# A change to a kernel

A Trainium2 kernel in raw Bass for eight cores. Each change is traced through the code before it is run; then its result is given, and at the end why.

## The inputs

From the reference program:

~~~python
D_MODEL = 1024
BATCH = 1
SEQ = 2048
DEPTH = 1
CHUNK = 64
Q_BLOCK = 128
EPS = 1e-6
FOX_HEADS = 8
FOX_HD = 64
FOX_W = FOX_HEADS * FOX_HD
MLA_HEADS = 8
MLA_NOPE = 64
MLA_ROPE = 32
MLA_V = 64
Q_LORA = 256
KV_LORA = 128
ROPE_THETA = 10000.0
MLA_W = MLA_HEADS * MLA_V
MIX_W = FOX_W + MLA_W
IN_SIZES = (FOX_W, FOX_W, FOX_W, FOX_HEADS, Q_LORA, KV_LORA, MLA_ROPE)
IN_COLS = int(sum(IN_SIZES))
IN_SPLITS = [int(s) for s in np.cumsum(IN_SIZES)[:-1]]
D_FF = 4 * D_MODEL
kernel_name = "hymba_fox_mla_sqrelu_block"
_drawn_inputs = setup_inputs
def setup_inputs(seed: int = 0) -> dict:
    key = jax.random.key(seed)
    ks = jax.random.split(key, 16)
    L = DEPTH
    def w(k, shape, fan_in):
        return jax.random.normal(k, shape, jnp.float32) * fan_in ** -0.5
    def gain(k, shape):
        return 1.0 + 0.05 * jax.random.normal(k, shape, jnp.float32)
    return {
        "x": jax.random.normal(ks[0], (BATCH, SEQ, D_MODEL), jnp.float32),
        "g_mix": gain(ks[1], (L, D_MODEL)),
        "w_in": w(ks[2], (L, D_MODEL, IN_COLS), D_MODEL),
        "b_f": 3.0 + 0.5 * jax.random.normal(ks[3], (L, FOX_HEADS), jnp.float32),
        "g_q": gain(ks[4], (L, Q_LORA)),
        "w_q_up": w(ks[5], (L, Q_LORA, MLA_HEADS * (MLA_NOPE + MLA_ROPE)), Q_LORA),
        "g_kv": gain(ks[6], (L, KV_LORA)),
        "w_kv_up": w(ks[7], (L, KV_LORA, MLA_HEADS * (MLA_NOPE + MLA_V)), KV_LORA),
        "w_o": w(ks[8], (L, MIX_W, D_MODEL), MIX_W),
        "g_mlp": gain(ks[9], (L, D_MODEL)),
        "w_ff1": w(ks[10], (L, D_MODEL, D_FF), D_MODEL),
        "w_ff2": w(ks[11], (L, D_FF, D_MODEL), D_FF),
        "g_final": gain(ks[12], (D_MODEL,)),
    }
def setup_inputs(seed=0):
    import zlib
    import numpy as np
    out = dict(_drawn_inputs(seed))
    spreads = {}
    factors = {'g_mix': 2.825, 'g_q': 8.0, 'g_kv': 8.0, 'g_mlp': 4.827}
    for name, (base, spread) in spreads.items():
        noise = np.random.default_rng([zlib.crc32(name.encode()), seed]).standard_normal(out[name].shape)
        drawn = base * np.exp(spread * noise) if base else spread * noise
        out[name] = __import__('jax').numpy.asarray(drawn.astype(out[name].dtype))
    for name, factor in factors.items():
        out[name] = (out[name] * factor).astype(out[name].dtype)
    return out
~~~

## The kernel

This version passes the check below. Parts that the changes do not touch are left out, as marked.

~~~python
from contextlib import ExitStack
import numpy as np
import concourse.bass as bass
from concourse import mybir
F32 = mybir.dt.float32
F32R = mybir.dt.float32r
BF16 = mybir.dt.bfloat16
ALU = mybir.AluOpType
ACT = mybir.ActivationFunctionType
AX_X = mybir.AxisListType.X
CORES = 8
P = 128
SEQ, D_MODEL, D_FF = 2048, 1024, 4096
HEADS, HD = 8, 64
ROPE = 32
MLA_K = HD + ROPE
CHUNK = 64
EPS = 1e-6
ROPE_THETA = 10000.0
Q_LORA, KV_LORA = 256, 128
KC = D_MODEL // P
OWN = SEQ // CORES
BT = 256
BLOCKS = 1 + SEQ // BT
# ... lines 25 to 32 left out
W_K, W_V = W_HEADS + KV_LORA, W_HEADS + MISC
# ... lines 34 to 57 left out
def project(nc, io, keep, feat, v_dram, aug, fixed):
    with ExitStack() as ctx:
# ... lines 60 to 62 left out
        XC = KC // QTR
# ... lines 64 to 75 left out
        Q_SLOTS, Q_RAW = 3, 2
# ... lines 77 to 80 left out
        square, lanes = sb("square", [P, 2, XC, BT]), sb("lanes", [P, 2, XC, BT])
        rstd, rstd_t = sb("rstd", [P, 2, BT]), sb("rstd_t", [P, BLOCKS, 2])
        var, dev = sb("var", [P, 2, BT]), sb("dev", [P, 2, BT])
        root, rough = sb("root", [P, BT]), sb("rough", [P, BT])
        lat_raw, lat_sq = sb("lat_raw", [P, 2, BT]), sb("lat_sq", [P, 2, BT])
        lat_n = sb("lat_n", [P, BT])
        ql_raw = keep["absorb_raw"][:, :, :].rearrange("p a b -> p (a b)").rearrange("p (i c) -> p i c", i=2)
        ql_sq = sb("ql_sq", [P, 2, BT])
        pack = sb("pack", [P, 2, PACK])
        kr_a, kr_b = sb("kr_a", [P, 2, ROPE]), sb("kr_b", [P, 2, ROPE])
        trig = sb("trig", [P, 2, 2, 2 * ROPE])
# ... lines 92 to 97 left out
        ident, trig_q = keep["ident"], keep["trig_q"]
        banks = [keep["psum"][:, i, :].rearrange("p (a c) -> p a c", a=2) for i in range(8)]
        lat_ps, sum_ps = banks[2], banks[7]
# ... lines 101 to 107 stand in the diff
        x_landed = [sem(f"x_landed{i}") for i in range(QTR)]
        w_landed = [sem(f"w_landed{i}") for i in range(RAW)]
        wq_landed = [sem(f"wq_landed{i}") for i in range(Q_RAW)]
        trig_landed = [sem(f"trig_landed{i}") for i in range(2)]
        x_high, x_ready, squared, summed = sem("x_high"), sem("x_ready"), sem("squared"), sem("summed")
        w_high, w_ready = sem("w_high"), sem("w_ready")
        wq_high, wq_ready = sem("wq_high"), sem("wq_ready")
        plain_done, plain_high = sem("plain_done"), sem("plain_high")
        absorb_high, absorb_split = sem("absorb_high"), sem("absorb_split")
        nq, absorb = absorb_places(keep)
        q_chunk_done, k_done, lat_done, v_done = sem("q_chunk_done"), sem("k_done"), sem("lat_done"), sem("v_done")
        sums_done, var_done, dev_done = sem("sums_done"), sem("var_done"), sem("dev_done")
        rstd_t_done, lat_in, k_read, v_read, q_read = (sem("rstd_t_done"), sem("lat_in"), sem("k_read"),
                                                       sem("v_read"), sem("q_read"))
        lat_squared, q_lat_squared = sem("lat_squared"), sem("q_lat_squared")
# ... lines 123 to 125 left out
        q_split, absorb_landed = sem("q_split"), sem("absorb_landed")
        up_landed, up_high, up_ready = sem("up_landed"), sem("up_high"), sem("up_ready")
        rope_done, rope_in, rope_added = sem("rope_done"), sem("rope_in"), sem("rope_added")
        k_high, k_low = sem("k_high"), sem("k_low")
# ... lines 130 to 132 left out
        PLACE = {n: i for i, n in enumerate([1, 2, 0, *range(3, BLOCKS)])}
        QUARTERS = [(n, q) for q in range(QTR) for n in (1, 2)] + [(n, q) for n in (0, *range(3, BLOCKS)) for q in range(QTR)]
        XI = {x: i for i, x in enumerate(QUARTERS)}
        RINGED = [x for x in QUARTERS if x[1] > 0]
# ... lines 137 to 146 stand in the diff
            return (wk_hi, wk_lo, i, W_K) if i < KC else (wv_hi, wv_lo, i - KC, W_V)
        def rope_raw(r):
            first = 4 * (r // 2) + r % 2
            return keep["q_raw"][2 * ROPE:3 * ROPE, first:first + 3:2, :]
        with nc.Block() as block:
            @block.sync
            def _(sp):
# ... lines 154 to 161 left out
                def load_w(i):
                    if i >= RAW:
                        sp.wait_ge(w_ready, i - RAW + 1)
                    src, width = (io["w_k"][i], W_K) if i < KC else (io["w_v"][i - KC], W_V)
                    sp.dma_start(w_raw[:, i % RAW, 0:width], src).then_inc(w_landed[i % RAW], 16)
                def load_wq(i):
                    if i >= Q_RAW:
                        sp.wait_ge(wq_ready, i - Q_RAW + 1)
                    sp.dma_start(wq_raw[:, i % Q_RAW, :], io["w_q"][i]).then_inc(wq_landed[i % Q_RAW], 16)
# ... lines 171 to 180 left out
                def store_keys(n, b):
                    sp.wait_ge(k_low, 2 * (n - 1) + b + 1)
# ... lines 183 to 185 left out
                def store_values(n, t):
                    sp.wait_ge(v_read, 2 * (n - 1) + t + 1)
                    sp.dma_start(v_dram[:, :, 2 * (n - 1) + t, :].rearrange("h p d -> p h d"),
                                 v_stage[t].rearrange("p g c -> p (g c)").rearrange("p (h d) -> p h d", h=HEADS)
                                 ).then_inc(v_stored[t], 16)
# ... lines 191 to 203 left out
                for q in range(QTR):
                    load_x(0, q)
                load_wq(0)
# ... lines 207 to 225 stand in the diff
                    if n + 1 < BLOCKS:
                        for q in range(QTR):
                            load_x(n + 1, q)
                    else:
# ... lines 230 to 232 left out
                        sp.wait_ge(q_split, 1)
                        sp.dma_start(keep["absorb_raw"][:, :, :], io["w_absorb"]).then_inc(absorb_landed, 16)
# ... lines 235 to 243 left out
                sp.wait_ge(absorb_landed, 16)
                for b in range(2):
                    sp.wait_ge(k_stored[b], 32 * (BLOCKS - 1))
                    sp.wait_ge(v_stored[b], 16 * (BLOCKS - 1))
                    sp.wait_ge(gate_stored[b], 16 * (BLOCKS - 1))
            @block.gpsimd
            def _(pool):
                def add(out, a, b):
                    return nc.gpsimd.tensor_tensor(out, a, b, ALU.add)
                def add_squares(n, q):
# ... lines 254 to 257 left out
                    if q > 1:
                        pool.wait_ge(summed, ADDED[n, q - 1])
                    add(lane, lane, square[:, RING[n, q] % 2]).then_inc(summed, 1)
                    if q == QTR - 1:
                        pool.wait_ge(summed, ADDED[n, q])
                        add(lane[:, 0, :], lane[:, 0, :], lane[:, 1, :]).then_inc(summed, 1)
                def low_keys(n, b):
                    pool.wait_ge(k_high, 2 * (n - 1) + b + 1)
                    nc.gpsimd.tensor_tensor(k_stage[:, b, 1].bitcast(F32R), k_stage[:, b, 1], k_stage[:, b, 0],
                                            ALU.subtract).then_inc(k_low, 1)
# ... lines 268 to 277 left out
                for n in range(3, BLOCKS):
                    if n > 3:
                        low_keys(n - 1, 1)
                    if n + 1 < BLOCKS:
                        for q in range(QTR):
                            add_squares(n + 1, q)
                    else:
                        pool.wait_ge(up_high, 1)
# ... lines 286 to 303 stand in the diff
                    i, place = XI[n, q], PLACE[n]
                    act.wait_ge(x_landed[i % QTR], 16 * (i // QTR + 1))
                    if n in (0, 3):
# ... lines 307 to 311 left out
                    nc.scalar.activation(act_hi[:, place % 2, cols(q, XC), :], x_sb[:, i % QTR, :, :], ACT.Copy
                                         ).then_inc(x_high, 1)
                    if q == 0:
                        if place >= 2:
                            before = ("x", [1, 2, 0, *range(3, BLOCKS)][place - 2])
                            act.wait_ge(sums_done, ORDER[before] + 1)
                        dst = lanes[:, place % 2]
                    else:
                        ring = RING[n, q]
                        if ring >= 2:
                            act.wait_ge(summed, ADDED[RINGED[ring - 2]])
                        dst = square[:, ring % 2]
                    nc.scalar.activation(dst, x_sb[:, i % QTR, :, :], ACT.Square).then_inc(squared, 1)
                def high_weight(i):
# ... lines 326 to 328 left out
                    hi, _, c, width = w_place(i)
                    nc.scalar.activation(hi[:, c, :], w_raw[:, i % RAW, 0:width], ACT.Identity, scale=gains[:, c:c + 1]
                                         ).then_inc(w_high, 1)
                def high_query_weight(c):
                    act.wait_ge(wq_landed[c % Q_RAW], 16 * (c // Q_RAW + 1))
                    if c >= Q_SLOTS:
                        act.wait_ge(q_chunk_done, c - Q_SLOTS + 1)
# ... lines 336 to 344 stand in the diff
                        act.wait_ge(sums_done, ORDER["lat", n - 2] + 1)
                    nc.scalar.activation(lat_sq[:, n % 2, :], lat_raw[:, n % 2, :], ACT.Square).then_inc(lat_squared, 1)
                def values(n, t):
                    act.wait_ge(v_done, 2 * (n - 1) + t + 1)
                    act.wait_ge(rstd_t_done, n)
                    if n > 1:
                        act.wait_ge(v_stored[t], 16 * (n - 1))
                        act.wait_ge(turned, n - 1)
                    else:
                        act.wait_ge(w_ready, 2 * KC)
                    scale = rstd_t[:, n, t:t + 1]
                    nc.scalar.activation(pack[:, t, GATE0:PACK], v_ps[t][:, 0, HALF // 2:HALF // 2 + MISC], ACT.Identity,
                                         scale=scale)
                    nc.scalar.activation(v_stage[t], v_ps[t][:, :, 0:HALF // 2], ACT.Identity, scale=scale).then_inc(v_read, 1)
                def high_keys(n, b):
                    act.wait_ge(k_read, 2 * (n - 1) + b + 1)
                    nc.scalar.activation(k_stage[:, b, 0].bitcast(F32R), k_stage[:, b, 1], ACT.Copy).then_inc(k_high, 1)
                def gates(n):
                    if n == 1:
                        act.wait_ge(const_landed, 16 * 7)
                    act.wait_ge(turned, n)
                    nc.scalar.activation(keep["krs"][0:GATE0, cols(n - 1, BT)], turn_ps[0:GATE0, :], ACT.Copy)
                    if n > 1:
                        act.wait_ge(gate_done, n - 1)
                    steps = ((gate_z, turn_ps[rows, :], ACT.Identity, 1.0, bias[rows, :]),
                             (gate_e, gate_z[rows, :], ACT.Abs, 1.0, 0.0),
                             (gate_e, gate_e[rows, :], ACT.Exp, -1.0, 0.0),
                             (gate_l, gate_e[rows, :], ACT.Ln, 1.0, 1.0))
                    for k, (dst, src, func, scale, add) in enumerate(steps):
                        op = nc.scalar.activation(dst[rows, :], src, func, scale=scale, bias=add)
                        if k == 0:
                            op.then_inc(turn_read, 1)
                            act.wait_ge(turn_read, n)
                        elif k < 3:
                            op.then_inc(gate_step, 1)
                            act.wait_ge(gate_step, 2 * (n - 1) + k)
                        else:
                            op.then_inc(gate_log, 1)
                for kind, *which in FIRST_LOADS:
# ... lines 384 to 423 stand in the diff
                            high(n + 1, q)
                    else:
# ... lines 426 to 448 stand in the diff
                nc.vector.memset(ones[:, :], 1.0)
                nc.vector.memset(carry[:, :], 0.0).then_inc(consts_set, 1)
                def low(n, q):
# ... lines 452 to 454 left out
                    nc.vector.tensor_tensor(act_lo[:, place % 2, cols(q, XC), :], x_sb[:, i % QTR, :, :], hi, ALU.subtract
                                            ).then_inc(x_ready, 1)
                def low_weight(i):
                    dve.wait_ge(w_high, i + 1)
                    hi, lo, c, width = w_place(i)
                    nc.vector.scalar_tensor_tensor(lo[:, c, :], w_raw[:, i % RAW, 0:width], gains[:, c:c + 1],
                                                   hi[:, c, :].bitcast(F32), ALU.mult, ALU.subtract).then_inc(w_ready, 1)
                def low_query_weight(c):
                    dve.wait_ge(wq_high, c + 1)
                    nc.vector.scalar_tensor_tensor(wq[1][c % Q_SLOTS], wq_raw[:, c % Q_RAW, :], gains[:, c:c + 1],
                                                   wq[0][c % Q_SLOTS].bitcast(F32), ALU.mult, ALU.subtract).then_inc(wq_ready, 1)
                def variance(norm):
                    kind, _ = norm
# ... lines 468 to 480 stand in the diff
                    link(nc.vector.tensor_tensor(out, root[:, :], rough[:, :], ALU.mult))
                def norm_tokens(n):
                    inverse(("x", n), rstd[:, PLACE[n] % 2, :])
                def by_token(n):
                    if n == 1:
                        dve.wait_ge(const_landed, 16 * 7)
                    for t in range(2):
                        op = nc.vector.tensor_tensor_reduce(junk[:, :], rstd[:, PLACE[n] % 2, cols(t, P)], ident[:, :], 1.0,
                                                            0.0, ALU.mult, ALU.max, rstd_t[:, n, t:t + 1])
                        if t == 0:
                            link(op)
                        else:
# ... lines 493 to 499 stand in the diff
                    nc.vector.tensor_tensor(lat_raw[:, n % 2, :], src, rstd[:, PLACE[n] % 2, :], ALU.mult).then_inc(lat_in, 1)
                def rotary_key(n):
                    dve.wait_ge(v_read, 2 * n)
                    dve.wait_ge(trig_landed[n % 2], 16 * ((n + 1) // 2))
                    raw, angle, half = pack[:, :, TURNED:PACK], trig[:, n % 2, :, :], ROPE // 2
                    hi, lo, again = (pack[:, :, cols(k, ROPE)] for k in range(3))
                    nc.vector.tensor_tensor(kr_a[:, :, :], raw, angle[:, :, 0:ROPE], ALU.mult)
                    nc.vector.tensor_tensor(kr_b[:, :, 0:half], raw[:, :, half:], angle[:, :, ROPE:ROPE + half], ALU.mult)
                    link(nc.vector.tensor_tensor(kr_b[:, :, half:], raw[:, :, 0:half], angle[:, :, ROPE + half:], ALU.mult))
                    link(nc.vector.tensor_tensor(kr_a[:, :, :], kr_a[:, :, :], kr_b[:, :, :], ALU.add))
                    link(nc.vector.tensor_copy(hi.bitcast(F32R), kr_a[:, :, :]))
                    nc.vector.tensor_copy(again, hi)
                    nc.vector.tensor_tensor(lo, kr_a[:, :, :], hi, ALU.subtract).then_inc(roped, 1)
                    dve.wait_ge(roped, n)
                def read_keys(n, b):
# ... lines 515 to 519 left out
                    nc.vector.tensor_tensor(k_stage[:, b, 1], k_ps(n, b)[:, :, :], wide(rstd[:, PLACE[n] % 2, :], 2),
                                            ALU.mult).then_inc(k_read, 1)
                def rotate(r):
                    b, odd = divmod(r, 2)
                    if odd == 0:
                        dve.wait_ge(rope_done, b + 1)
                    if r >= 2:
                        dve.wait_ge(rope_added, r - 1)
                    for k, out in enumerate((rope_raw(r), square[2 * ROPE:3 * ROPE, r % 2])):
                        src = rope_ps[b][odd * 2 * ROPE + k * ROPE:odd * 2 * ROPE + (k + 1) * ROPE, :, :]
                        last = nc.vector.scalar_tensor_tensor(out, src, MLA_K ** -0.5, wide(trig_q[cols(k, ROPE), :], 2),
                                                              ALU.mult, ALU.mult)
                    last.then_inc(rope_in, 1)
                def read_queries():
# ... lines 534 to 536 left out
                    nc.vector.tensor_tensor(ql_raw[:, :, :], q_ps[2][:, :, :], wide(r, 2), ALU.mult).then_inc(q_read, 1)
                    for b in range(2):
                        for odd in range(2):
                            heads = slice(4 * b + odd, 4 * b + odd + 3, 2)
                            nc.vector.scalar_tensor_tensor(q_raw[0:HD, heads, :], q_ps[b][cols(odd, HD), :, :], HD ** -0.5,
                                                           wide(r[0:HD], 2), ALU.mult, ALU.mult).then_inc(q_read, 1)
# ... lines 543 to 548 left out
                def norm_query():
# ... lines 550 to 554 left out
                    nc.vector.tensor_tensor(lo[:, :, :], ql_raw[:, :, :], hi[:, :, :].bitcast(F32), ALU.subtract
                                            ).then_inc(q_split, 1)
                    dve.wait_ge(q_split, 1)
                def gate_sums(n):
                    dve.wait_ge(gate_log, n)
                    if n > 2:
                        dve.wait_ge(gate_stored[n % 2], 32 * ((n - 1) // 2))
                    link(nc.vector.scalar_tensor_tensor(gate_l[rows, :], gate_z[rows, :], 0.0, gate_l[rows, :], ALU.min,
                                                        ALU.subtract))
                    link(nc.vector.tensor_tensor_scan(gate_c[rows, :], gate_l[rows, :], gate_l[rows, :], carry[rows, 0:1],
                                                      ALU.add, ALU.bypass))
                    nc.vector.tensor_copy(carry[rows, :], gate_c[rows, BT - 1:BT])
                    link(nc.vector.tensor_copy(gate_hi[rows, n % 2, :], gate_c[rows, :]))
                    nc.vector.tensor_tensor(gate_lo[rows, n % 2, :], gate_c[rows, :], gate_hi[rows, n % 2, :].bitcast(F32),
# ... lines 569 to 611 stand in the diff
                variance(("x", 3))
                norm_tokens(3)
                by_token(3)
                for n in range(3, BLOCKS):
                    if n > 3:
                        read_keys(n - 1, 1)
                    read_latent(n)
# ... lines 619 to 642 stand in the diff
                                                   nq[0][:, cols(b, 2), :].bitcast(F32), ALU.mult, ALU.subtract)
            @block.tensor
            def _(pe):
# ... lines 646 to 667 left out
                def query_up(out, m):
                    for i in range(2):
                        op = product(out, [w[:, i, cols(m, P)] for w in up],
                                     [q[:, i, :] for q in (keep["ql_hi"], keep["ql_lo"])], i == 0, i == 1)
                    return op
                def sum_over(norm, parts):
                    i = ORDER[norm]
                    if i > 0:
                        pe.wait_ge(var_done, i)
# ... lines 677 to 679 left out
                def sums(n):
                    pe.wait_ge(summed, TOTALED[n])
                    sum_over(("x", n), [lanes[:, PLACE[n] % 2, 0, :]])
                def latent_sums(n):
                    pe.wait_ge(lat_squared, n)
                    sum_over(("lat", n), [lat_sq[:, n % 2, :]])
                def turn(n):
                    pe.wait_ge(roped, n)
                    pe.wait_ge(lat_in, max(n, 2))
                    if n > 1:
                        pe.wait_ge(turn_read, n - 1)
# ... lines 691 to 697 stand in the diff
                        pe.wait_ge(k_read, 2)
                    if n == 3 and t == 0:
                        pe.wait_ge(q_read, 1)
# ... lines 701 to 716 stand in the diff
                            if c == KC - 1 and m % 2 == 1:
                                last.then_inc(k_done, 1)
# ... lines 719 to 737 stand in the diff
                        last = product(q_ps[m // 2][:, m % 2, :], [w[c % Q_SLOTS][:, cols(m, P)] for w in wq], acts(0, c),
                                       c == 0 and m % 2 == 0, c == KC - 1, True)
                    last.then_inc(q_chunk_done, 1)
                sums(3)
                for n in range(3, BLOCKS):
                    pe.wait_ge(x_ready, XI[n, QTR - 1] + 1)
                    pe.wait_ge(lat_in, n - 1)
                    pe.wait_ge(turn_read, n - 1)
                    for c in range(KC):
# ... lines 747 to 757 stand in the diff
                        pe.wait_ge(k_read, 2 * (n - 2) + b + 1)
                        for m in (2 * b, 2 * b + 1):
                            for c in range(KC):
                                last = k_part(n, m, c)
                        last.then_inc(k_done, 1)
                        if b == 0:
# ... lines 764 to 779 stand in the diff
def absorb_places(keep):
    w_nq, w_abs = HEADS // 2 * OWN, HEADS // 2 * P
# ... lines 782 to 784 left out
def fox(nc, io, keep, feat, v_dram, aug, fixed):
    with ExitStack() as ctx:
# ... lines 787 to 799 left out
        sums = q_raw[:, 4:8, :]
# ... lines 801 to 813 left out
        nq, absorb = absorb_places(keep)
# ... lines 815 to 829 left out
        before = [("max", 0, k) for k in range(6)] + [("row", 0, 0)]
# ... lines 831 to 854 left out
        rope_raw = q_raw[2 * ROPE:3 * ROPE, :, :]
# ... lines 856 to 862 left out
        with nc.Block() as block:
# ... lines 864 to 894 left out
            def _(pool):
# ... lines 896 to 902 left out
                nc.gpsimd.tensor_tensor(qb[0:HD, heads, :], q_raw[0:HD, heads, :], qa[0:HD, heads, :].bitcast(F32),
                                        ALU.subtract).then_inc(q_ready, 1)
                pool.wait_ge(q_ready, 2)
                rest = qr[2 * ROPE:3 * ROPE, heads, :]
                nc.gpsimd.tensor_copy(rest, rope_raw[:, heads, :]).then_inc(qr_step, 1)
                pool.wait_ge(qr_step, 2)
                nc.gpsimd.tensor_tensor(rest, rope_raw[:, heads, :], rest.bitcast(F32), ALU.subtract).then_inc(qr_ready, 1)
                pool.wait_ge(qr_ready, 2)
            @block.scalar
            def _(act):
                def repeat_keys(h):
                    act.wait_ge(k_landed[h % 2], 32 * (h // 2 + 1))
                    nc.scalar.activation(kb[0:HD, h % 2, :], ka[0:HD, h % 2, :].bitcast(F32), ACT.Copy).then_inc(kb_ready, 1)
# ... lines 916 to 934 left out
                def turn_queries(half):
                    act.wait_ge(q_high, half + 1)
                    heads = cols(half, GROUP)
                    nc.scalar.activation(qb[HD:P, heads, :], qa[0:HD, heads, :].bitcast(F32), ACT.Copy).then_inc(q_turned, 1)
# ... lines 939 to 945 left out
                nc.scalar.activation(by_parity(qabs_hi, 0), absorbed(0), ACT.Copy).then_inc(abs_high, 1)
# ... lines 947 to 949 left out
                nc.scalar.activation(by_parity(qabs_hi, 1), absorbed(1), ACT.Copy).then_inc(abs_high, 1)
# ... lines 951 to 967 left out
            def _(dve):
                link = Chain(dve, dve_step)
                def low_absorbed(g):
                    dve.wait_ge(abs_high, g + 1)
                    nc.vector.tensor_tensor(by_parity(qabs_lo, g), absorbed(g), by_parity(qabs_hi, g).bitcast(F32),
                                            ALU.subtract).then_inc(abs_ready, 1)
                def rotary_rest(half):
                    heads = cols(half, GROUP)
                    rest = qr[2 * ROPE:3 * ROPE, heads, :]
                    nc.vector.tensor_copy(rest, rope_raw[:, heads, :]).then_inc(qr_step, 1)
                    dve.wait_ge(qr_step, half + 1)
                    nc.vector.tensor_tensor(rest, rope_raw[:, heads, :], rest.bitcast(F32), ALU.subtract).then_inc(qr_ready, 1)
                def split_queries(half):
# ... lines 981 to 983 left out
                    nc.vector.tensor_tensor(qb[0:HD, heads, :], q_raw[0:HD, heads, :], qa[0:HD, heads, :].bitcast(F32),
                                            ALU.subtract).then_inc(q_ready, 1)
                def read(x):
                    kind, h, k = x
# ... lines 988 to 1039 left out
            def _(pe):
# ... lines 1041 to 1044 left out
                def score_chunk(x):
                    kind, h, k = x
# ... lines 1047 to 1152 left out
def latent(nc, io, keep, o_hi, o_lo):
    with ExitStack() as ctx:
# ... lines 1155 to 1179 left out
        cleared, added, summed = sem("cleared"), sem("added"), sem("summed")
# ... lines 1181 to 1189 left out
        with nc.Block() as block:
# ... lines 1191 to 1197 left out
            def _(pool):
# ... lines 1199 to 1202 left out
                nc.gpsimd.tensor_tensor(o_lo[:, 0:4, :], keep["q_raw"][:, 0:4, :], o_hi[:, 0:4, :].bitcast(F32),
                                        ALU.subtract).then_inc(fox_ready, 1)
            @block.scalar
            def _(act):
# ... lines 1207 to 1215 left out
                def copy_output(g, t):
# ... lines 1217 to 1219 left out
                    nc.scalar.activation(o_sb[:, t, :], o_ps[:, t, :], ACT.Copy).then_inc(copied, 1)
# ... lines 1221 to 1223 left out
                nc.scalar.activation(wv[0][:, :, :], wv_raw[:, :, :], ACT.Copy).then_inc(wv_high, 1)
                for i in range(NU):
# ... lines 1226 to 1228 left out
                    if i == FOX_AT - 2:
                        act.wait_ge(fox_normed, 1)
                        nc.scalar.activation(o_hi[:, 0:4, :], keep["q_raw"][:, 0:4, :], ACT.Copy).then_inc(fox_high, 1)
                    if i in SPLIT_AT:
                        k = SPLIT_AT.index(i)
                        act.wait_ge(weights_landed, 16 * W_RAW)
                        nc.scalar.activation(w_hi[:, k // 2, cols(k % 2, HALF)], keep["w_raw"][:, k // 2, cols(k % 2, HALF)],
                                             ACT.Copy).then_inc(w_high, 1)
# ... lines 1237 to 1239 left out
            def _(dve):
                link = Chain(dve, dve_step)
# ... lines 1242 to 1260 left out
                def norm(g, t, k):
# ... lines 1262 to 1336 left out
def finish(nc, io, keep, o_hi, o_lo, out):
    with ExitStack() as ctx:
# ... lines 1339 to 1381 left out
        normed, up_done, up_high, up_ready = sem("normed"), sem("up_done"), sem("up_high"), sem("up_ready")
# ... lines 1383 to 1385 left out
        summed, factor_done, y_done, final_in, dev_in, dev_done = (
            sem("summed"), sem("factor_done"), sem("y_done"), sem("final_in"), sem("dev_in"), sem("dev_done"))
# ... lines 1388 to 1393 left out
        with nc.Block() as block:
# ... lines 1395 to 1485 left out
            def _(dve):
                link = Chain(dve, dve_step)
                def low_weight(i):
                    dve.wait_ge(w_high, i + 1 - W_SPLIT)
                    nc.vector.tensor_tensor(w_lo[i % RING], raw[:, i % RAW, :], w_hi[i % RING].bitcast(F32),
                                            ALU.subtract).then_inc(w_ready, 1)
# ... lines 1492 to 1565 left out
                def last_inverse(t):
                    var, dev, r, a = (small[:, k, t:t + 1] for k in (VAR2, DEV2, ROOT2, ROUGH2))
# ... lines 1568 to 1675 left out
        keep = {"psum": kept.enter_context(nc.psum_tensor("psum", [P, 8, HALF], F32))}
# ... lines 1677 to 1741 left out
def kernel(**inputs):
# ... lines 1743 to 1781 left out
    for core in range(CORES):
# ... lines 1783 to 1785 left out
    io = {k: nc.dram_tensor(k, v.shape, mybir.dt.from_np(v.dtype), kind="ExternalInput").ap() for k, v in maps[0].items()}
# ... lines 1787 to 1790 left out
    for core in range(CORES):
        out[core::CORES] = results[core]["out"]
    return out[None]
~~~

## The check

Each version is built for the chip and then run in the instruction-level simulator with its race detector on. The run must end, and the outputs must be finite and agree with the reference within bounds. A version can fail by a data race, a semaphore race, a deadlock, NaN or inf, wrong values, a read of memory that it has not written, or a refusal by the build. The simulator fills memory that was never written with NaN and refuses most reads of bytes that still belong to an earlier tile. The race detector takes semaphore waits and drains, with what follows from them, as order. Queue order serves between TensorE's matmuls and transposes, except in the row-tile case below; on another engine it does not order a compute instruction's write after an earlier compute instruction's read, whatever the distance. It also counts as data races, when nothing orders them, two engines on one PSUM bank and 32-partition quadrant, reads included; two matmuls from different row tiles of one tiling mode into one bank and quadrant; and two Pool instructions in which different Q7 cores both read or both write the same 16 partitions, the cores being counted from each operand's start partition. A wait on an engine's compute instruction covers its earlier compute instructions. Most reads of SBUF or PSUM bytes last written under another tensor's name are refused, padding included.

## Change 1, to the kernel above

~~~diff
--- before.py
+++ after.py
@@ -101,7 +101,7 @@
         turn_ps = lat_ps[0:TURNED, 1, :]
         v_ps = [keep["psum"][:, 3 + 2 * t:5 + 2 * t, :] for t in range(2)]
         q_ps = [banks[0], banks[1], banks[3]]
-        rope_ps, plain_ps = (banks[3], banks[5]), (banks[4], banks[6])
+        rope_ps, plain_ps = (banks[3], banks[4]), (banks[5], banks[6])
         def k_ps(n, b):
             return banks[5 + b] if n == 1 else banks[b]
         gains_landed, const_landed, consts_set = sem("gains_landed"), sem("const_landed"), sem("consts_set")
@@ -137,10 +137,14 @@
         RING = {x: i for i, x in enumerate(RINGED)}
         ADDED = {x: i + 1 + sum(q == QTR - 1 for _, q in RINGED[:i]) for x, i in RING.items()}
         TOTALED = {n: ADDED[n, QTR - 1] + 1 for n in PLACE}
-        NORMS = [("x", 1), ("x", 2), ("lat", 1), ("lat", 2), ("x", 0), ("x", 3), ("q", 0), ("lat", 3)]
-        for n in range(4, BLOCKS):
-            NORMS += [("x", n), ("lat", n)]
+        QUERY_NORM = 5
+        NORMS = [("x", 1), ("x", 2), ("lat", 1), ("lat", 2), ("x", 0)]
+        for n in range(3, BLOCKS):
+            NORMS += [("x", n)] + [("q", 0)] * (n == QUERY_NORM) + [("lat", n)]
         ORDER = {norm: i for i, norm in enumerate(NORMS)}
+        DEVIATIONS = [("x", 1), ("x", 2), ("lat", 1), ("lat", 2), ("x", 0), ("x", 3)]
+        for n in range(3, BLOCKS):
+            DEVIATIONS += [("q", 0)] * (n == QUERY_NORM) + [("lat", n)] + [("x", n + 1)] * (n + 1 < BLOCKS)
         FIRST_LOADS = [x for c in range(KC) for x in (("x", *QUARTERS[c]), ("w", c))]
         rows = slice(GATE0, GATE0 + HEADS)
         def w_place(i):
@@ -207,19 +211,20 @@
                 load_wq(1)
                 for b in range(2):
                     store_keys(1, b)
+                store_values(1, 0)
                 load_wq(2)
-                store_values(1, 0)
                 load_wq(3)
                 store_values(1, 1)
                 for q in range(QTR):
                     load_x(3, q)
+                load_wq(4)
+                store_values(2, 0)
                 for b in range(2):
                     store_keys(2, b)
-                load_wq(4)
-                for t in range(2):
-                    store_values(2, t)
+                store_values(2, 1)
+                load_wq(5)
                 store_gates(1)
-                for i in range(5, KC):
+                for i in range(6, KC):
                     load_wq(i)
                 for n in range(3, BLOCKS):
                     load_trig(n)
@@ -286,18 +291,20 @@
                         nc.gpsimd.tensor_tensor(up_lo_flat, keep["work_raw"][:, :], up_hi_flat.bitcast(F32), ALU.subtract
                                                 ).then_inc(up_ready, 1)
                     low_keys(n, 0)
+                pool.wait_ge(k_low, 2 * (BLOCKS - 1) - 1)
+                for r in range(4):
+                    pool.wait_ge(rope_in, r + 1)
+                    if r >= 2:
+                        pool.wait_ge(rope_added, r - 1)
+                    out = rope_raw(r)
+                    nc.gpsimd.tensor_tensor(out, out, square[2 * ROPE:3 * ROPE, r % 2], ALU.add).then_inc(rope_added, 1)
+                pool.wait_ge(rope_added, 4)
                 low_keys(BLOCKS - 1, 1)
                 pool.wait_ge(k_low, 2 * (BLOCKS - 1))
-                for r in range(4):
-                    if r == 2:
-                        pool.wait_ge(rope_added, 2)
-                        pool.wait_ge(absorb_high, 1)
-                        nc.gpsimd.tensor_tensor(absorb[1], keep["absorb_raw"][:, :, :], absorb[0].bitcast(F32), ALU.subtract
-                                                ).then_inc(absorb_split, 1)
-                        pool.wait_ge(absorb_split, 1)
-                    pool.wait_ge(rope_in, r + 1)
-                    out = rope_raw(r)
-                    nc.gpsimd.tensor_tensor(out, out, square[2 * ROPE:3 * ROPE, r % 2], ALU.add).then_inc(rope_added, 1)
+                pool.wait_ge(absorb_high, 1)
+                nc.gpsimd.tensor_tensor(absorb[1], keep["absorb_raw"][:, :, :], absorb[0].bitcast(F32), ALU.subtract
+                                        ).then_inc(absorb_split, 1)
+                pool.wait_ge(absorb_split, 1)
             @block.scalar
             def _(act):
                 def high(n, q):
@@ -336,9 +343,9 @@
                     nc.scalar.activation(wq[0][c % Q_SLOTS], wq_raw[:, c % Q_RAW, :], ACT.Identity, scale=gains[:, c:c + 1]
                                          ).then_inc(wq_high, 1)
                 def deviation(norm):
-                    i = ORDER[norm]
-                    act.wait_ge(var_done, i + 1)
-                    nc.scalar.activation(dev[:, i % 2, :], var[:, i % 2, :], ACT.Sqrt).then_inc(dev_done, 1)
+                    act.wait_ge(var_done, ORDER[norm] + 1)
+                    kind = int(norm[0] != "x")
+                    nc.scalar.activation(dev[:, kind, :], var[:, kind, :], ACT.Sqrt).then_inc(dev_done, 1)
                 def latent_square(n):
                     act.wait_ge(lat_in, n)
                     if n > 2:
@@ -384,40 +391,40 @@
                     (high if kind == "x" else high_weight)(*which)
                 for i in range(KC, 2 * KC):
                     high_weight(i)
-                deviation(("x", 1))
+                    if i == KC + 2:
+                        deviation(("x", 1))
                 deviation(("x", 2))
-                for n in (1, 2):
-                    latent_square(n)
                 high_query_weight(0)
                 high_query_weight(1)
                 for b in range(2):
                     high_keys(1, b)
-                high_query_weight(2)
+                for n in (1, 2):
+                    latent_square(n)
                 for t in range(2):
                     values(1, t)
                 for q in range(QTR):
                     high(0, q)
-                deviation(("lat", 1))
+                    if q == 1:
+                        deviation(("lat", 1))
+                high_query_weight(2)
                 for b in range(2):
                     high_keys(2, b)
                 values(2, 0)
                 gates(1)
+                values(2, 1)
                 deviation(("lat", 2))
-                deviation(("x", 0))
-                values(2, 1)
                 for q in range(QTR):
                     high_query_weight(Q_SLOTS + q)
                     high(3, q)
+                    if q == 1:
+                        deviation(("x", 0))
                 for c in range(Q_SLOTS + QTR, KC):
                     high_query_weight(c)
+                gates(2)
+                deviation(("x", 3))
                 for n in range(3, BLOCKS):
                     if n > 3:
                         high_keys(n - 1, 1)
-                    else:
-                        gates(2)
-                        deviation(("x", 3))
-                        act.wait_ge(q_read, 1)
-                        nc.scalar.activation(ql_sq[:, :, :], ql_raw[:, :, :], ACT.Square).then_inc(q_lat_squared, 1)
                     latent_square(n)
                     if n + 1 < BLOCKS:
                         for q in range(QTR):
@@ -426,23 +433,26 @@
                         act.wait_ge(up_landed, 16)
                         act.wait_ge(k_done, 2 * (n - 1))
                         nc.scalar.activation(up_hi_flat, keep["work_raw"][:, :], ACT.Copy).then_inc(up_high, 1)
-                    if n == 3:
+                    if n == QUERY_NORM - 1:
+                        act.wait_ge(q_read, 1)
+                        nc.scalar.activation(ql_sq[:, :, :], ql_raw[:, :, :], ACT.Square).then_inc(q_lat_squared, 1)
+                    values(n, 0)
+                    if n == QUERY_NORM:
                         deviation(("q", 0))
-                    for t in range(2):
-                        values(n, t)
-                    deviation(("lat", n))
+                    values(n, 1)
                     high_keys(n, 0)
                     gates(n)
+                    deviation(("lat", n))
                     if n + 1 < BLOCKS:
                         deviation(("x", n + 1))
                 high_keys(BLOCKS - 1, 1)
                 act.wait_ge(k_done, 2 * (BLOCKS - 1))
-                act.wait_ge(absorb_landed, 16)
-                nc.scalar.activation(absorb[0], keep["absorb_raw"][:, :, :], ACT.Copy).then_inc(absorb_high, 1)
                 for b in range(2):
                     act.wait_ge(plain_done, b + 1)
                     nc.scalar.activation(nq[0][:, cols(b, 2), :], plain_ps[b][:, :, :], ACT.Copy, scale=MLA_K ** -0.5
                                          ).then_inc(plain_high, 1)
+                act.wait_ge(absorb_landed, 16)
+                nc.scalar.activation(absorb[0], keep["absorb_raw"][:, :, :], ACT.Copy).then_inc(absorb_high, 1)
             @block.vector
             def _(dve):
                 link = Chain(dve, dve_step)
@@ -468,13 +478,13 @@
                     i = ORDER[norm]
                     dve.wait_ge(sums_done, i + 1)
                     width = {"x": D_MODEL, "lat": KV_LORA, "q": Q_LORA}[kind]
-                    nc.vector.tensor_scalar(var[:, i % 2, :], sum_ps[:, i % 2, :], 1.0 / width, EPS, ALU.mult, ALU.add
-                                            ).then_inc(var_done, 1)
+                    nc.vector.tensor_scalar(var[:, int(kind != "x"), :], sum_ps[:, i % 2, :], 1.0 / width, EPS, ALU.mult,
+                                            ALU.add).then_inc(var_done, 1)
                 def inverse(norm, out):
-                    i = ORDER[norm]
-                    dve.wait_ge(dev_done, i + 1)
-                    v = var[:, i % 2, :]
-                    link(nc.vector.reciprocal(root[:, :], dev[:, i % 2, :]))
+                    kind = int(norm[0] != "x")
+                    dve.wait_ge(dev_done, DEVIATIONS.index(norm) + 1)
+                    v = var[:, kind, :]
+                    link(nc.vector.reciprocal(root[:, :], dev[:, kind, :]))
                     link(nc.vector.tensor_tensor(rough[:, :], root[:, :], root[:, :], ALU.mult))
                     link(nc.vector.tensor_tensor(rough[:, :], rough[:, :], v, ALU.mult))
                     link(nc.vector.tensor_scalar(rough[:, :], rough[:, :], -0.5, 1.5, ALU.mult, ALU.add))
@@ -493,7 +503,7 @@
                             op.then_inc(rstd_t_done, 1)
                             dve.wait_ge(rstd_t_done, n)
                 def read_latent(n):
-                    dve.wait_ge(lat_done, n)
+                    dve.wait_ge(lat_done, max(n, 2))
                     if n > 2:
                         dve.wait_ge(lat_squared, n - 2)
                     src = lat_ps[:, int(n == 2), :]
@@ -569,43 +579,50 @@
                                             ALU.subtract).then_inc(gate_done, 1)
                     dve.wait_ge(gate_done, n)
                 def norm_of_latent(n):
-                    variance(("lat", n))
                     inverse(("lat", n), lat_n[:, :])
                     norm_latent(n)
                 dve.wait_ge(consts_set, 1)
                 dve.wait_ge(gains_landed, 16)
                 for kind, *which in FIRST_LOADS:
                     (low if kind == "x" else low_weight)(*which)
-                for i in range(KC, 2 * KC):
+                for i in range(KC, KC + 3):
                     low_weight(i)
                 variance(("x", 1))
-                variance(("x", 2))
+                for i in range(KC + 3, KC + 5):
+                    low_weight(i)
                 norm_tokens(1)
                 by_token(1)
-                read_latent(1)
+                for i in range(KC + 5, 2 * KC):
+                    low_weight(i)
+                variance(("x", 2))
                 for b in range(2):
                     read_keys(1, b)
                 norm_tokens(2)
                 by_token(2)
-                read_latent(2)
-                for c in range(Q_SLOTS):
+                for n in (1, 2):
+                    read_latent(n)
+                for c in range(2):
                     low_query_weight(c)
                 for b in range(2):
                     read_keys(2, b)
                 for q in range(QTR):
                     low(0, q)
+                    if q == 1:
+                        variance(("lat", 1))
+                low_query_weight(2)
                 rotary_key(1)
                 norm_of_latent(1)
-                norm_of_latent(2)
+                variance(("lat", 2))
                 gate_sums(1)
-                variance(("x", 0))
-                norm_tokens(0)
-                rotary_key(2)
                 for q in range(QTR):
                     low_query_weight(Q_SLOTS + q)
                     low(3, q)
+                    if q == 0:
+                        rotary_key(2)
+                        variance(("x", 0))
                 for c in range(Q_SLOTS + QTR, KC):
                     low_query_weight(c)
+                norm_tokens(0)
                 read_queries()
                 dve.wait_ge(q_chunk_done, KC)
                 nc.vector.memset(keep["krs"][GATE0:P, :].bitcast(F32), 1.0)
@@ -619,24 +636,29 @@
                     if n + 1 < BLOCKS:
                         for q in range(QTR):
                             low(n + 1, q)
-                    gate_sums(n - 1)
-                    if n == 3:
+                    norm_of_latent(n - 1)
+                    if n == QUERY_NORM:
                         variance(("q", 0))
                         inverse(("q", 0), lat_n[:, :])
                         norm_query()
+                    gate_sums(n - 1)
                     rotary_key(n)
-                    norm_of_latent(n)
+                    variance(("lat", n))
+                    if n + 1 == BLOCKS:
+                        dve.wait_ge(summed, TOTALED[n])
+                        for r in range(2):
+                            rotate(r)
                     read_keys(n, 0)
                     if n + 1 < BLOCKS:
                         variance(("x", n + 1))
                         norm_tokens(n + 1)
                         by_token(n + 1)
                 n = BLOCKS - 1
+                for r in range(2, 4):
+                    rotate(r)
+                norm_of_latent(n)
                 gate_sums(n)
                 read_keys(n, 1)
-                dve.wait_ge(summed, TOTALED[n])
-                for r in range(4):
-                    rotate(r)
                 for b in range(2):
                     dve.wait_ge(plain_high, b + 1)
                     nc.vector.scalar_tensor_tensor(nq[1][:, cols(b, 2), :], plain_ps[b][:, :, :], MLA_K ** -0.5,
@@ -691,7 +713,7 @@
                     for t in range(2):
                         op = nc.tensor.transpose(turn_ps[:, cols(t, P)], pack[:, t, 0:TURNED], ident[:, :])
                     op.then_inc(turned, 1)
-                def values(n, t, between=None):
+                def values(n, t):
                     if n > 1:
                         pe.wait_ge(v_read, 2 * (n - 2) + t + 1)
                     if n == 1 and t == 1:
@@ -701,16 +723,27 @@
                     for c in range(KC):
                         if n == 1 and t == 0:
                             pe.wait_ge(w_ready, KC + c + 1)
-                        if c == KC // 2 and between is not None:
-                            sums(between)
                         last = v_part(n, t, c)
                     last.then_inc(v_done, 1)
+                def queries_up():
+                    pe.wait_ge(up_ready, 1)
+                    pe.wait_ge(q_split, 1)
+                    pe.wait_ge(v_read, 2 * (BLOCKS - 1) - 1)
+                    for t in range(2):
+                        for m in (2 * t, 2 * t + 1):
+                            last = query_up(rope_ps[t][:, m % 2, :], 4 + m)
+                        last.then_inc(rope_done, 1)
+                    pe.wait_ge(v_read, 2 * (BLOCKS - 1))
+                    for m in range(4):
+                        last = query_up(plain_ps[m // 2][:, m % 2, :], m)
+                        if m % 2 == 1:
+                            last.then_inc(plain_done, 1)
                 pe.wait_ge(consts_set, 1)
                 for c in range(KC):
                     pe.wait_ge(w_ready, c + 1)
                     pe.wait_ge(x_ready, XI[2, c // XC] + 1)
-                    if c == KC - 1:
-                        sums(1)
+                    if c >= KC - 2:
+                        sums(c - (KC - 3))
                     for n in (1, 2):
                         for m in range(4):
                             last = k_part(n, m, c, True)
@@ -719,19 +752,20 @@
                         last = lat_part(n, c, True)
                         if c == KC - 1:
                             last.then_inc(lat_done, 1)
-                sums(2)
                 values(1, 0)
                 values(1, 1)
                 latent_sums(1)
                 values(2, 0)
                 turn(1)
                 latent_sums(2)
-                values(2, 1, between=0)
+                values(2, 1)
                 pe.wait_ge(k_read, 4)
                 pe.wait_ge(v_read, 3)
                 for c in range(KC):
                     pe.wait_ge(wq_ready, c + 1)
                     pe.wait_ge(x_ready, XI[0, c // XC] + 1)
+                    if c == 2:
+                        sums(0)
                     if c == KC // 2:
                         turn(2)
                     for m in range(W_Q // P):
@@ -747,11 +781,13 @@
                         last = lat_part(n, c)
                     last.then_inc(lat_done, 1)
                     values(n, 0)
-                    if n == 3:
+                    if n == QUERY_NORM:
                         pe.wait_ge(q_lat_squared, 1)
                         sum_over(("q", 0), [ql_sq[:, i, :] for i in range(2)])
                     values(n, 1)
                     latent_sums(n)
+                    if n + 1 == BLOCKS:
+                        queries_up()
                     for b in range(2):
                         if n == 3:
                             pe.wait_ge(q_read, 5)
@@ -764,16 +800,6 @@
                             turn(n)
                             if n + 1 < BLOCKS:
                                 sums(n + 1)
-                pe.wait_ge(up_ready, 1)
-                pe.wait_ge(v_read, 2 * (BLOCKS - 1))
-                for t in range(2):
-                    for m in (2 * t, 2 * t + 1):
-                        last = query_up(rope_ps[t][:, m % 2, :], 4 + m)
-                    last.then_inc(rope_done, 1)
-                for m in range(4):
-                    last = query_up(plain_ps[m // 2][:, m % 2, :], m)
-                    if m % 2 == 1:
-                        last.then_inc(plain_done, 1)
 UNIT = 4
 UNITS = KT // UNIT
 MAX_CHUNKS = [(1, 0, None), (1, 1, None), (1, 2, 0), (1, 3, HALF), (0, 0, 0), (0, 1, HALF)]
~~~

### Trace

1. Hunks in order.
   - `rope_ps` becomes banks 3,4 and `plain_ps` becomes banks 5,6.
   - `NORMS` moves the query norm to block 5, and `DEVIATIONS` is new.
   - SP reorders the `load_wq` and store calls.
   - Pool does the four rope adds before `low_keys(8,1)`, and the absorb split last.
   - ACT `deviation` indexes `var`/`dev` by kind, and its calls move. `ql_sq` moves to n=4, and absorb goes after the plain reads.
   - DVE: `variance`/`inverse` are by kind, `read_latent` waits `max(n, 2)`, low weights are split, `norm_of_latent` is deferred by one block, and rotates 0,1 come before `read_keys(8,0)`.
   - PE: `sums(1)` and `sums(2)` fall inside the first loop, `sums(0)` at c=2, and `queries_up` before block 8's keys.

2. Do the sum orders agree? `NORMS` is x1,x2,lat1,lat2,x0,x3,lat3,x4,lat4,x5,q,lat5,x6... In PE code, `c >= KC - 2` gives `sums(6-5=1)` and `sums(7-5=2)`, then latent 1, latent 2, `sums(0)`, `sums(3)`. The loop gives lat3,x4,lat4,x5, then q between the two values of n=5, then lat5,x6. DVE `variance` runs in the same sequence. The last trip n=8 has lat8 and no x9. All three agree.

3. Does ACT match `DEVIATIONS`? ACT runs x1 (i=KC+2), x2, lat1, lat2, x0 (after `high(3,1)`), x3, then lat3,x4,lat4,x5,q,lat5,x6. The list for n=5 is q,lat5,x6. `dev_done` is therefore counted correctly, although it differs from `NORMS` in construction.

4. Can a kind slot be overwritten early? `variance(("x", 2))` writes `var[:,0]` after `norm_tokens(1)`, whose linked operations have finished. `variance(x0)` follows `norm_tokens(2)`, and `variance(x3)` follows `norm_tokens(0)`. For slot 1, lat2 follows `norm_of_latent(1)`, and lat3 follows `norm_of_latent(2)` in trip 3. In trip 5 the order is `norm_of_latent(4)`, q variance and inverse, then lat5. ACT writes `dev[kind]` only after `var_done` of that norm, which DVE raises after its old reads. DVE's own read of `var` follows `dev_done`, which implies `var_done`. The slots hold.

5. First phase: does `sums(2)` at c=7 block? It needs `var_done>=1`. DVE `variance(x1)` stands after `low_weight(KC+2)`, which needs `w_high` KC+3. ACT issues that before `deviation(x1)`. SP's weight loads wait only on `w_ready`. PE at c=6 has already issued `sums(1)`. No cycle arises, and bank 7 alternates PE and DVE by `sums_done`/`var_done`.

6. `read_latent(1)` reads bank 2 while PE might still write latent 2 there. `dve.wait_ge(lat_done, max(n, 2))` requires both, and `turn(1)` waits `lat_in` 2. The bank is clean.

7. Early chain. DVE `norm_tokens(2)` needs `deviation(x2)`, placed before the query weights on ACT. Then `lat_in` 1,2 leads to `latent_square`, then PE `latent_sums(1)` after `values(1,1)`, which needs `k_read` 2. DVE `variance(lat1)` follows `low(0,1)`, and ACT's `deviation(lat1)` follows `high(0,1)`. `low_query_weight(2)` needs `load_wq(2)`, behind `store_values(1,0)` (`v_read` 1) and `wq_ready` 1. All of these are earlier. `rotary_key(1)` feeds `turn(1)`, which frees ACT `values(2,0)`. ACT work before that includes `high_query_weight(2)`, so it does not wait on itself.

8. SP: `load_x(3,q)`, `load_wq(4)` (needs `wq_ready` 3), `store_values(2,0)` (`v_read` 3), keys 2, `store_values(2,1)` (`v_read` 4), and `load_wq(5)` (`wq_ready` 4). ACT reaches `values(2,1)` before `high_query_weight(3)`, and chunk 3 is already loaded by then. Weight 5 needs `q_chunk_done` 3. PE c=2 does `sums(0)` with `var_done>=4`, met by `variance(lat2)` ahead of DVE's weight 3. Weight 7 needs chunk 4, with `turn(2)` at c=4 needing `roped` 2. DVE `rotary_key(2)` precedes `low_query_weight(4)`. Progress holds.

9. `rstd` slots: `norm_tokens(0)` writes slot 0 (place 2) after `read_latent(1)` and `read_keys(1)`. `norm_tokens(3)` writes slot 1 after the readers of block 2. Linked operations lie between.

10. Deferred latent: `lat_raw[n%2]`. In trip n, `read_latent(n)` writes one slot while `norm_of_latent(n-1)` reads the other. That slot is rewritten in trip n+1, after the links of `norm_tokens(n+1)`. `latent_square` is guarded by `lat_squared, n - 2`. `lat_n` is rewritten for q only after a link in `inverse`.

11. Query norm at 5: `ql_raw` lies in `absorb_raw`. ACT squares it at n=4 after `q_read` 1. The DMA waits `q_split` 1, which follows `q_lat_squared` through PE's sum and the DVE variance. ACT `deviation(q)` follows `values(5,0)`, and PE's q sum precedes `values(5,1)`. DVE needs `high(6,*)` and `deviation(lat4)`, both earlier.

12. `queries_up` at n=8. Banks 3,4 were `v_ps[0]`, read under `v_read` 15, and the wait is `2*8-1=15`. Banks 5,6 wait for 16. `up_ready` comes from ACT's `up_high`, before ACT's `values(8,0)`, and Pool's subtract. DVE rotates 0,1 read bank 3 after `rope_done` 1 while PE may write 4, then 5,6, then keys in 0,1. No shared bank. Under these waits the old plan's bank 5 for rope would have collided with `v_ps[1]`. The new split fits the two waits.

13. Rope adds: DVE writes `square` after `summed >= TOTALED[8]`, so Pool's reads are over. Pool waits `k_low` 15 before the adds. That needs `read_keys(8,0)`, placed after rotates 0,1, which do not wait for Pool's rope adds. `rotate(2)` needs `rope_added` 1 and `rotate(3)` needs 2. Pool at r=2 waits `rope_in` 3. No cycle arises. The Pool core change (start partition 64 against 0) is fenced by `k_low` 15 before and `rope_added` 4 after. The Trainium skill's GPSIMD Engine Reference says consecutive Pool instructions are no barrier.

14. Tail: ACT's `nq[0]` write follows `high_keys(8,1)`, thus `k_read` 16, after DVE's last latent and gate work, and `k_done` 16, after PE's query products. DVE reads plain bank b only after `plain_high` b+1, while ACT may read the other bank. Absorb last uses `absorb_landed`, and Pool's subtract waits `absorb_high`.

15. One place is not decidable. `read_keys(1, b)` now follows low weights KC+5..15 with no link between. If `k_stage` shared bytes with `w_raw`, that would matter. Its allocation and lines 515 to 519 are left out. Similarly `high_query_weight(0)` precedes `lat_in`, but the `wk`/`wv` weights stay live for later blocks, so wq would not lie there.

16. Weighing: no fault is found in counts, banks, slots or wait cycles. The riskiest new access is rope products into banks 3,4 during block 8, closed by `pe.wait_ge(v_read, 2 * (BLOCKS - 1) - 1)`. The residual risk is the hidden aliasing of step 15. The forecast is a pass.

Verdict before the run: it passes the check (chance of passing: 80 in 100).

### Result

The version passed the check. It also gave the right result on a Trainium2 chip.

## Why change 1 passed

A near version failed with a data race:

~~~text
PsumBankConflict: PSUM bank conflict (core 0): DVE READ(psum) and the earlier PE WRITE(psum) both use PSUM bank 2, partitions 0-31, and nothing orders them: the earlier instruction is PE instruction #242 and engine DVE is only synchronized with PE instructions through #227.
Prior Instruction I-1972 :  PE Matmult out=[dt.float32@psum_set+1280:[[4096, 128], [1, 256]]] in=[dt.float32r@k_work_hi_set+3840:[[4096, 128], [1, 256]], dt.float32r@p_wk_lo_set+4992:[[5120, 128], [1, 128]]] start_tensor_calc=False stop_tensor_calc=True tile_size=(128, 128) tile_position=(0, 0)  update:S[p_lat_done]++1
[cut]
~~~

From that version to this one:

~~~diff
--- before.py
+++ after.py
@@ -504,5 +504,5 @@
                             dve.wait_ge(rstd_t_done, n)
                 def read_latent(n):
-                    dve.wait_ge(lat_done, n)
+                    dve.wait_ge(lat_done, max(n, 2))
                     if n > 2:
                         dve.wait_ge(lat_squared, n - 2)
~~~

The easiest place to break is PSUM bank 2. `lat_ps` is `banks[2]`, and `read_latent` takes `lat_ps[:, int(n == 2), :]`, so the latents of blocks 1 and 2 are two halves of one bank. In PE's first loop both `lat_part(n, c, True)` chains run for n = 1 and 2, and the last chunk raises `lat_done` once for each. After count 1, PE is still writing block 2's half.

`dve.wait_ge(lat_done, max(n, 2))` makes `read_latent(1)` wait for both.

The near version has `dve.wait_ge(lat_done, n)` there. Its message shows DVE reading bank 2 while synchronized only through PE #227; the unordered writer is PE #242, a matmul that updates `p_lat_done`. Disjoint columns do not help: by the check's stated rule and the PSUM page, two engines on one bank and 32-partition quadrant conflict.

The passing kernel before the change had wait value n too. There `variance(("x", 2))` stood before `read_latent(1)`. It waits for `sums(2)`, which PE issued after the whole first loop, and a wait on an engine's compute instruction covers its earlier compute instructions. The change moves `sums(2)` to the start of c = 7, ahead of the latent matmuls, so that cover is gone and the wait must carry the order.

The trace in hindsight. The forecast was right. Step 6 decided it: it names bank 2 and the wait for both latents. It does not say that moving `sums(2)` removed the former protection.

Step 8's counts stand: `c - Q_SLOTS + 1` with c = 5 and 3 slots gives 3, and for weight 7 it gives `q_chunk_done` 5, which is chunk 4 counted from 0, with `turn(2)` ahead of that chunk's products.

Steps 4, 9 and 10 lean on `link`, whose body is left out. The simulator's pass shows that no race came of step 15's doubt about shared bytes; it does not tell whether the bytes are shared.

To carry over. When a sum or other wait target moves ahead of matmuls in PE's order, check each reader that relied on it for a whole PSUM bank, including columns it does not read itself.
